# A change to a kernel

A Trainium2 kernel in raw Bass. Each change is traced through the code before it is run; then its result is given, and at the end why.

## The inputs

From the reference program:

~~~python
D_MODEL = 1024
BATCH = 1
SEQ = 512
DEPTH = 2
CHUNK = 64
Q_BLOCK = 128
DSA_Q_BLOCK = 64
ROPE_THETA = 10000.0
HEAD_DIM = 64
LN_EPS = 1e-5
DIFF_HEADS = 4
DIFF_V_DIM = 2 * HEAD_DIM
DSA_HEADS = 8
IDX_HEADS = 4
DSA_TOPK_MAX = 256
IDX_W_SCALE = (IDX_HEADS * HEAD_DIM) ** -0.5
FOX_HEADS = 8
N_BRANCH = 3
BRANCH_WIDTH = 512
N_EXPERTS = 32
N_GROUPS = 4
EXPERTS_PER_GROUP = N_EXPERTS // N_GROUPS
TOP_K = 2
D_EXPERT = 512
MOE_BLOCK = 128
DEEPNORM_ALPHA = (2 * DEPTH) ** 0.25
DEEPNORM_BETA = (8 * DEPTH) ** -0.25
DIFF_QK_WIDTH = DIFF_HEADS * 2 * HEAD_DIM
DIFF_V_WIDTH = DIFF_HEADS * DIFF_V_DIM
DSA_WIDTH = DSA_HEADS * HEAD_DIM
IDX_Q_WIDTH = IDX_HEADS * HEAD_DIM
FOX_WIDTH = FOX_HEADS * HEAD_DIM
IN_SPLITS = (DIFF_QK_WIDTH, DIFF_QK_WIDTH, DIFF_V_WIDTH,
             DSA_WIDTH, DSA_WIDTH, DSA_WIDTH,
             IDX_Q_WIDTH, HEAD_DIM, IDX_HEADS,
             FOX_WIDTH, FOX_WIDTH, FOX_WIDTH, FOX_HEADS,
             N_BRANCH * D_MODEL)
def setup_inputs(seed: int = 0) -> dict:
    key = jax.random.key(seed)
    ks = jax.random.split(key, 20)
    def nrm(k, shape, scale):
        return jax.random.normal(k, shape, jnp.float32) * scale
    x = nrm(ks[0], (BATCH, SEQ, D_MODEL), 1.0)
    offset = jax.random.randint(ks[1], (BATCH, 1), 0, SEQ, dtype=jnp.int32)
    positions = offset + jnp.arange(SEQ, dtype=jnp.int32)[None, :]
    return {
        'x': x,
        'positions': positions,
        'ln_in_g': 1.0 + nrm(ks[2], (D_MODEL,), 0.02),
        'ln_in_b': nrm(ks[3], (D_MODEL,), 0.02),
        'w_in': nrm(ks[4], (DEPTH, D_MODEL, IN_WIDTH), D_MODEL ** -0.5),
        'b_forget': 3.0 + nrm(ks[5], (DEPTH, FOX_HEADS), 0.5),
        'diff_lam': nrm(ks[6], (DEPTH, 4, HEAD_DIM), 0.1),
        'diff_norm_g': 1.0 + nrm(ks[7], (DEPTH, DIFF_V_DIM), 0.02),
        'w_br': nrm(ks[8], (DEPTH, N_BRANCH, BRANCH_WIDTH, D_MODEL),
                    BRANCH_WIDTH ** -0.5 * DEEPNORM_BETA),
        'w_o': nrm(ks[9], (DEPTH, D_MODEL, D_MODEL), D_MODEL ** -0.5 * DEEPNORM_BETA),
        'ln1_g': 1.0 + nrm(ks[10], (DEPTH, D_MODEL), 0.02),
        'ln1_b': nrm(ks[11], (DEPTH, D_MODEL), 0.02),
        'w_router': nrm(ks[12], (D_MODEL, N_EXPERTS), D_MODEL ** -0.5),
        'b_router': nrm(ks[13], (N_EXPERTS,), 0.01),
        'w_gate': nrm(ks[14], (DEPTH, N_EXPERTS, D_MODEL, D_EXPERT), D_MODEL ** -0.5),
        'w_up': nrm(ks[15], (DEPTH, N_EXPERTS, D_MODEL, D_EXPERT), D_MODEL ** -0.5),
        'w_down': nrm(ks[16], (DEPTH, N_EXPERTS, D_EXPERT, D_MODEL),
                      D_EXPERT ** -0.5 * DEEPNORM_BETA),
        'ln2_g': 1.0 + nrm(ks[17], (DEPTH, D_MODEL), 0.02),
        'ln2_b': nrm(ks[18], (DEPTH, D_MODEL), 0.02),
    }
def setup_inputs(seed=0):
    import zlib
    import numpy as np
    out = dict(_drawn_inputs(seed))
    spreads = {}
    factors = {'diff_norm_g': 3.552}
    for name, (base, spread) in spreads.items():
        noise = np.random.default_rng([zlib.crc32(name.encode()), seed]).standard_normal(out[name].shape)
        drawn = base * np.exp(spread * noise) if base else spread * noise
        out[name] = __import__('jax').numpy.asarray(drawn.astype(out[name].dtype))
    for name, factor in factors.items():
        out[name] = (out[name] * factor).astype(out[name].dtype)
    return out
~~~

## The kernel

This version passes the check below. Parts that the changes do not touch are left out, as marked.

~~~python
import math
from contextlib import ExitStack
import numpy as np
import concourse.bass as bass
from concourse import mybir
ALU = mybir.AluOpType
ACT = mybir.ActivationFunctionType
AX = mybir.AxisListType
F32 = mybir.dt.float32
BF16 = mybir.dt.bfloat16
I32 = mybir.dt.int32
F32R = mybir.dt.float32r
U32 = mybir.dt.uint32
P = 128
T = 512
NT = T // P
D = 1024
KD = D // P
DEPTH = 2
# ... lines 20 to 40 left out
PAIRS = 4
NSTEP = PAIRS * NT
Q_ORDER = (0, 3, 1, 2)
CAP = 64
NOV = (2 * T - 1) // CAP
OVQ = (T - 1) // CAP
NBLK = NEXP + NOV
# ... lines 48 to 53 stand in the diff
UNIT = PIECE // 4
# ... lines 55 to 59 left out
    def __init__(self, book, name, sem, turns=NTURN):
        self.book, self.sem, self.turns = book, sem, turns
# ... lines 62 to 64 left out
        book.live[name] = self.n
    def tick(self, key=None, by=1):
        s = self.book.scope
        self.n[s] += by
        if key is not None:
            self.marks[key] = (s, self.n[s])
        return by
# ... lines 72 to 85 left out
    def at(self, key, l=0, i=NTURN - 1):
        s, n = self.marks.get(key, ("pre", 0))
        return self.value(s, n, l, i)
# ... lines 89 to 94 left out
        self.totals, self.marks, self.live, self.where, self.scope = {}, {}, {}, {}, "pre"
# ... lines 96 to 99 left out
class Bank:
    def __init__(self, book, b, tensor, full, read):
        self.t = tensor
        self.full = Signal(book, f"bank{b}", full)
        self.read = read
def trunk(nc, book, ins, out):
# ... lines 106 to 111 left out
    with ExitStack() as ctx:
        def sb(name, shape, dt=F32):
            return ctx.enter_context(nc.sbuf_tensor(name, shape, dt))
        def signal(name, turns=NTURN):
            return Signal(book, name, ctx.enter_context(nc.semaphore(name)), turns)
# ... lines 117 to 122 stand in the diff
        hT_hi, hT_lo = sb("hT_hi", [P, KD, T], F32R), sb("hT_lo", [P, KD, T], F32R)
        w_hi, w_lo = sb("w_hi", [P, 2, UNIT], F32R), sb("w_lo", [P, 2, UNIT], F32R)
        ring = sb("ring", [P, RING, PIECE])
# ... lines 126 to 137 left out
        br = sb("br", [P, NEXP])
# ... lines 139 to 147 left out
        scr = sb("scr", [P, 18176])
        qT = scr[:, 0:2048].rearrange("p (b t) -> p b t", t=T)
        kT = scr[:, 2048:4096].rearrange("p (b t) -> p b t", t=T)
        v = scr[:, 4096:6144].rearrange("p (b t) -> p b t", t=T)
        yT = scr[:, 6144:10240].rearrange("p (b t) -> p b t", t=T)
        iqT = scr[:, 6144:7168].rearrange("p (b t) -> p b t", t=T)
        ikT = scr[:, 7168:7680]
        oT = scr[:, 10240:12288].rearrange("p (b t) -> p b t", t=T)
# ... lines 156 to 162 stand in the diff
        relu = [scr[:, 14336:14848], scr[:, 14848:15360]]
        ffx, ffe = scr[0:8, 15360:15872], scr[0:8, 15872:16384]
        lamv = scr[:, 7680:7936].rearrange("p (a d) -> p a d", d=HD)
        score3 = sb("score3", [P, T])
# ... lines 167 to 196 left out
        both = scr[:, RT + 816:RT + 880].bitcast(BF16).rearrange("p (t e) -> p t e", e=NEXP)
# ... lines 198 to 222 left out
        idle = ctx.enter_context(nc.semaphore("idle"))
# ... lines 224 to 229 left out
        land = [signal(f"land{s}", NTURN - 1) for s in range(XRING)]
# ... lines 231 to 252 left out
        p_ready = signal("p_ready")
# ... lines 254 to 259 stand in the diff
        scattered = signal("scattered")
# ... lines 261 to 280 left out
        pieces = ["idx"]
# ... lines 282 to 288 stand in the diff
            return slots[slot].rearrange("p (k c) -> p k c", k=k0)
        IDX_W, IWT, FFT = 424, 32, 64
        idx_cols = ring[:, in_slot["idx"], 0:KD * IDX_W].rearrange("p (k c) -> p k c", c=IDX_W)
        units = [(name, q) for name in pieces if name[1:] != "br" and name[:2] != "wo" for q in range(4)]
        unit_no = {unit: n for n, unit in enumerate(units)}
# ... lines 294 to 311 left out
        def wait_unit_used(eng, name, q, l):
# ... lines 313 to 315 left out
            else:
                b = book.where.get(key, 0)
                eng.wait_ge(bank[b].full.sem, bank[b].full.at(key, l))
        last_reader = {"wo0": ("m", NT - 1, 1), "wo1": ("m", NT - 1, 1)}
# ... lines 320 to 326 stand in the diff
            return Q_ORDER[n % NT]
        def tok(t):
            return slice(t * P, (t + 1) * P)
        with nc.Block() as block:
            def over_load(sp, one, j, b):
                sp.wait_ge(over_y.sem, over_y.value("over", 0, 0, b))
                alone(sp)
                e = sp.value_load(sched[0:1, bass.ds(j + 1, 1)], min_val=0, max_val=NEXP - 1)
                for s, w in enumerate((w_gate, w_up, w_down)):
                    src = w[one, bass.ds(e, 1)].rearrange("o q p c -> p (o q c)")
                    sp.dma_start(ring[:, s, :], src).then_inc(over_w.sem, over_w.tick(by=16))
                sp.wait_ge(over_y.sem, over_y.value("over", 1, 0, b))
                alone(sp)
            def alone(eng):
                eng.sem_inc(idle, 1)
# ... lines 342 to 345 left out
            def overflow(eng, l, body):
# ... lines 347 to 349 left out
                before = eng.snap(blocks_before[eng.engine], min_val=0, max_val=NOV * DEPTH)
# ... lines 351 to 358 left out
            def _(sp):
                book.scope = "pre"
                sp.dma_start(r1.bitcast(I32), positions[0].partition_broadcast(P)).then_inc(
                    pos_land.sem, pos_land.tick("all", 16))
                sp.dma_start(cf[:, :], c_f32).then_inc(pos_land.sem, pos_land.tick("all", 16))
                sp.dma_start(h[:, :, :], x[0].rearrange("(t p) d -> p t d", p=P)).then_inc(
                    x_land.sem, x_land.tick("all", 16))
                for src, dst in ((c_bf16, cb[:, :]),
# ... lines 367 to 370 left out
                    sp.dma_start(dst, src).then_inc(const_land.sem, const_land.tick("all", 16))
                count_blocks(sp)
                with sp.Fori(0, DEPTH) as l:
                    book.scope = "layer"
                    one = bass.ds(l, 1)
                    def multiplied(key, i=NTURN - 1):
                        b = book.where.get(key, 0)
                        sp.wait_ge(bank[b].full.sem, bank[b].full.at(key, l, i))
                        alone(sp)
                    def released(name):
                        if name in last_reader:
                            multiplied(last_reader[name])
                        else:
                            sp.wait_ge(lo_ready.sem, lo_ready.at((name, 3), l))
# ... lines 385 to 391 stand in the diff
                                    (b_forget[one, :].rearrange("o c -> c o"), b_f[FFT:FFT + 8, :]),
                                    (diff_lam[one].rearrange("o a d -> (o a d)").partition_broadcast(P),
                                     lamv[:, :, :].rearrange("p a d -> p (a d)")),
# ... lines 395 to 402 stand in the diff
                                     (w_in[one, :, COL["ik"]:COL["iw"] + 32].rearrange("o (k p) c -> p (o k) c", p=P),
# ... lines 404 to 406 left out
                        elif name[1:] == "br":
# ... lines 408 to 414 left out
                        for src, dst in parts:
                            sp.dma_start(dst, src).then_inc(land[s].sem, land[s].tick(name, 16))
                    def expert_piece(n, key, e):
                        s, m = expert_slot(n // 3, n % 3), n % 3
                        src = (w_gate, w_up, w_down)[m][one, e].rearrange("o q p c -> p (o q c)")
                        sp.dma_start(slots[s], src).then_inc(land[s].sem, land[s].tick(key, 16))
# ... lines 421 to 428 stand in the diff
                    with sp.Fori(0, NTURN - 1) as i:
                        book.scope = "pair"
                        for n in range(3 * EPT):
                            used(n, i)
                            after = n + XRING
# ... lines 434 to 442 left out
                    sp.wait_ge(got_used.sem, got_used.at(0, l))
                    alone(sp)
            @block.tensor
            def _(pe):
                mm = nc.tensor.matmul
                turn = {"pj": 0, "rope": 0}
                rope_src = {}
                def free(b, l=0, i=0):
                    pe.wait_ge(bank[b].read, bank[b].full.now(l, i))
                def filled(ins, b, key):
                    book.where[key] = b
                    ins.then_inc(bank[b].full.sem, bank[b].full.tick(key))
                def in_sbuf(b, key, l=0, i=NTURN - 1):
                    pe.wait_ge(bank[b].read, bank[b].full.at(key, l, i))
# ... lines 457 to 469 left out
                def split_product(out, a, b, first, last):
                    mm(out, a[0], b[1], start=first, stop=False)
                    mm(out, a[1], b[0], start=False, stop=False)
                    return mm(out, a[0], b[0], start=False, stop=last)
                def unit(name, q, l):
                    pe.wait_ge(lo_ready.sem, lo_ready.at((name, q), l))
                    parts = [unit_part(part, name, q) for part in (w_hi, w_lo)]
                    return lambda k, c=slice(None): [part[:, k, c] for part in parts]
                def hT(k, c=slice(None)):
                    return hT_hi[:, k, c], hT_lo[:, k, c]
                def project(key, l, name, q, b=None):
                    if b is None:
                        b = turn["pj"] % 4
                        turn["pj"] += 1
                    w = unit(name, q, l)
                    free(b, l)
                    for k in range(KD):
                        ins = split_product(bank[b].t, w(k), hT(k), k == 0, k == KD - 1)
                    filled(ins, b, key)
# ... lines 489 to 503 left out
                def landed(name, l):
                    s = in_slot[name]
                    pe.wait_ge(land[s].sem, land[s].at(name, l))
# ... lines 507 to 533 left out
                def queries_keys_values(br, l):
# ... lines 535 to 542 left out
                    first = turn["pj"]
                    turn["pj"] += NT
                    for q in range(4):
                        w = unit(name, q, l)
                        for t in range(NT):
# ... lines 548 to 550 left out
                            for k in range(2):
                                ins = split_product(bank[b].t, hT(2 * q + k, tok(t)), w(k), q + k == 0, q + k == 4)
# ... lines 553 to 555 left out
                            ins.then_inc(unit_used.sem, unit_used.tick((name, q)))
                def attention(br, l):
                    if br == "f":
                        pe.wait_ge(cum_ready.sem, cum_ready.at("cum", l))
                        for t in range(NT):
                            for what in "qk":
                                in_sbuf(book.where[(br + what, t)], (br + what, t), l)
                    else:
                        pe.wait_ge(roped.sem, roped.at((br + "k", KB - 1), l))
                    if br == "s":
                        pe.wait_ge(keep_ready.sem, keep_ready.at("keep", l))
                    for t in range(NT):
                        in_sbuf(book.where[(br + "v", t)], (br + "v", t), l)
                    def scores(n):
                        p, t = n // NT, tile_of(n)
                        W = width(t)
                        part = br != "s" or t == 0
# ... lines 573 to 578 left out
                        for j in range(2):
# ... lines 580 to 586 left out
                            else:
                                ins = mm(o[:, t * P:W], identb, causal_mask if br == "f" else chunk_mask,
                                         start=False, stop=True, skip_group_check=True)
                            filled(ins, b, ("score", br, n, j))
                    def turn_probs(n):
                        t = tile_of(n)
                        pe.wait_ge(p_ready.sem, p_ready.at((br, n), l))
                        for j in range(1 if br == "d" else 2):
                            b = 4 + (n % 2 if br == "d" else j)
                            free(b, l)
                            for k in range(t + 1):
# ... lines 598 to 606 stand in the diff
                            for k in range(t + 1):
                                ins = mm(bank[b].t[:, 0:P], ptb[:, n % 2, k * P:(k + 1) * P], v[:, k, tok(p)],
                                         start=(k == 0), stop=(k == t))
                        else:
                            for j in range(2):
                                in_sbuf(4 + j, ("pt", br, n, j), l)
                                for k in range(t + 1):
                                    ins = mm(bank[b].t[j * HD:(j + 1) * HD, 0:P],
                                             v[:, k, (2 * p + j) * HD:(2 * p + j + 1) * HD],
                                             ptb[:, n % 2, j * 512 + k * P:j * 512 + (k + 1) * P],
# ... lines 617 to 628 stand in the diff
                            values(n - 3)
                        if br == "d" and n >= 4:
# ... lines 631 to 648 stand in the diff
                    landed("wo1", l)
                    for t in range(NT):
                        for half in range(2):
                            b = 4 + (2 * t + half) % 4
                            free(b, l)
# ... lines 654 to 717 left out
                def expert_turn(l, i):
                    def piece_landed(e, m):
                        s, n = expert_slot(e, m), 3 * e + m
                        pe.wait_ge(land[s].sem, land[s].at(("first", n % XRING), l) + i * land[s].total["pair"]
# ... lines 722 to 751 left out
                book.scope = "pre"
# ... lines 753 to 759 stand in the diff
                count_blocks(pe)
                with pe.Fori(0, DEPTH) as l:
                    book.scope = "layer"
                    for b in range(4):
                        pe.wait_ge(bank[b].read, bank[b].full.now(l))
# ... lines 765 to 777 left out
                    for b in range(8):
                        pe.wait_ge(bank[b].read, bank[b].full.now(l))
# ... lines 780 to 782 left out
            def _(act):
                rope_n = [0]
                split = [0]
                def filled(b, key, l=0, i=NTURN - 1):
                    act.wait_ge(bank[b].full.sem, bank[b].full.at(key, l, i))
                def in_sbuf(b, key, l=0, i=NTURN - 1):
                    act.wait_ge(bank[b].read, bank[b].full.at(key, l, i))
                def copy(dst, b, src, scale=1.0):
                    nc.scalar.activation(dst, src, ACT.Copy, scale=scale).then_inc(bank[b].read, 1)
# ... lines 792 to 799 left out
                def split_to(last, l):
                    while split[0] <= unit_no[last]:
                        name, q = units[split[0]]
                        s = in_slot[name]
                        act.wait_ge(land[s].sem, land[s].at(name, l))
                        if split[0] >= 2:
                            wait_unit_used(act, *units[split[0] - 2], l)
                        nc.scalar.activation(unit_part(w_hi, name, q), raw_unit(name, q), ACT.Copy).then_inc(
                            hi_ready.sem, hi_ready.tick((name, q)))
                        split[0] += 1
                def take_z(key, l, scale=1.0, after=None):
# ... lines 811 to 816 left out
                    copy(z[r % 2], b, bank[b].t, scale)
                def take_projections(br, l):
# ... lines 819 to 825 stand in the diff
                            split_to(units[unit_no[key] + 1], l)
                            sc = SCALE if what == "q" else 1.0
                            if br == "f":
                                b = book.where.get(key, 0)
# ... lines 830 to 833 left out
                    split_to((br + "v", 3), l)
                    for t in range(NT):
                        b = book.where.get((br + "v", t), 0)
                        filled(b, (br + "v", t), l)
# ... lines 838 to 843 stand in the diff
                            act.wait_ge(max_ready.sem, max_ready.at((br, n), l))
                            if n >= 2:
                                for j in range(1 if br == "d" else 2):
                                    filled(4 + (n % 2 if br == "d" else j), ("pt", br, n - 2, j), l)
                            for j in range(2):
                                b = 2 * (n % 2) + j
# ... lines 850 to 865 stand in the diff
                                                     accum_out=ssq[m % 2]).then_inc(ssq_ready.sem, ssq_ready.tick(m))
                            else:
# ... lines 868 to 886 stand in the diff
                nc.scalar.activation(cos, z[1], ACT.Sin).then_inc(act_seq.sem, act_seq.tick("trig"))
                take_hT("ln0")
                act.wait_ge(const_land.sem, const_land.at("all"))
                nc.scalar.activation(wr_hi[:, 0:KD * NEXP], wr, ACT.Copy).then_inc(wr_hi_ready.sem, wr_hi_ready.tick("wr"))
                count_blocks(act)
                with act.Fori(0, DEPTH) as l:
# ... lines 893 to 902 left out
                    for t in range(1, NT):
                        for hd in range(IDX_H):
# ... lines 905 to 907 left out
                            nc.scalar.activation(relu[m % 2][:, 0:width(t)], bank[hd].t[:, 0:width(t)],
                                                 ACT.Relu).then_inc(bank[hd].read, 1)
# ... lines 910 to 922 left out
                    nc.scalar.activation(affT, bank[4].t[0:NEXP, :], ACT.Sigmoid).then_inc(
# ... lines 924 to 954 left out
            def _(dve):
# ... lines 956 to 960 left out
                def filled(b, key, l=0, i=NTURN - 1):
                    dve.wait_ge(bank[b].full.sem, bank[b].full.at(key, l, i))
                def in_sbuf(b, key, l=0, i=NTURN - 1):
                    dve.wait_ge(bank[b].read, bank[b].full.at(key, l, i))
                def split_to(last, l):
                    while split[0] <= unit_no[last]:
                        name, q = units[split[0]]
                        dve.wait_ge(hi_ready.sem, hi_ready.at((name, q), l))
                        V.tensor_tensor(unit_part(w_lo, name, q), raw_unit(name, q),
                                        unit_part(w_hi, name, q).bitcast(F32), ALU.subtract).then_inc(
                            lo_ready.sem, lo_ready.tick((name, q)))
                        split[0] += 1
                def take_hT(key, t, l):
                    for half in range(2):
                        b = 2 * (t % 2) + half
                        dst = slice(4 * half, 4 * half + 4), tok(t)
                        dve.wait_ge(hT_hi_ready.sem, hT_hi_ready.at((key, t, half), l))
                        V.tensor_tensor(hT_lo[:, dst[0], dst[1]], bank[b].t.rearrange("p (k c) -> p k c", c=P),
                                        hT_hi[:, dst[0], dst[1]].bitcast(F32), ALU.subtract).then_inc(bank[b].read, 1)
                def layer_norm(key, l, source):
# ... lines 981 to 989 left out
                    def normalise(t):
# ... lines 991 to 995 left out
                        V.scalar_tensor_tensor(h[:, t, :], h[:, t, :], rstd[:, t:t + 1], ln_b,
                                               ALU.mult, ALU.add).then_inc(h_ready.sem, h_ready.tick((key, t)))
# ... lines 998 to 1005 left out
                def rope(r, key, src_key, dst, l):
                    zb = book.where.get(src_key, 0)
                    in_sbuf(zb, src_key, l)
                    V.tensor_tensor(r1, z[r % 2], cos, ALU.mult).then_inc(dve_seq.sem, dve_seq.tick())
                    b = 4 + r % 2
                    filled(b, ("rope", r), l)
                    V.tensor_tensor(r2, bank[b].t, sin, ALU.mult).then_inc(bank[b].read, 1)
                    dve.wait_ge(dve_seq.sem, dve_seq.now(l))
                    in_sbuf(b, ("rope", r), l)
                    V.tensor_tensor(dst, r1, r2, ALU.add).then_inc(roped.sem, roped.tick(("n", r)))
# ... lines 1016 to 1032 left out
                def forget_sums(l):
                    in_sbuf(book.where.get("iwff", 0), "iwff", l)
                    V.scalar_tensor_tensor(ffe, ffx, -1.0, ffx, ALU.mult, ALU.min).then_inc(
# ... lines 1036 to 1041 left out
                    for part in range(3):
# ... lines 1043 to 1046 left out
                        V.tensor_copy(c_parts[32 * part:32 * part + 8, :], c_part).then_inc(
                            cum_ready.sem, cum_ready.tick("cum"))
                        dve.wait_ge(cum_ready.sem, cum_ready.now(l))
                def pick_keys(l, n, last):
                    for m in range(n, last):
                        t, r = 1 + m // (TOPK // 8), m % (TOPK // 8)
                        alone(dve)
                        link(V.max(top8, score[t]), l)
                        alone(dve)
                        link(V.match_replace(score[t], top8, score[t], TAKEN), l)
                        if r == TOPK // 8 - 1:
                            V.tensor_scalar(keep[:, (t - 1) * T:(t - 1) * T + width(t)], score[t], 0.5 * TAKEN, NEG,
                                            ALU.is_gt, ALU.mult).then_inc(keep_ready.sem, keep_ready.tick("keep"))
                def lambdas(l):
                    dve.wait_ge(lam_exp.sem, lam_exp.at("lam", l))
                    link(V.tensor_tensor(lamw[:, 6:7], lamw[:, 5:6], lamw[:, 4:5], ALU.subtract), l)
                    V.tensor_tensor(neg_lam, lamw[:, 6:7], laminit[:, 0:1], ALU.subtract).then_inc(
# ... lines 1064 to 1069 stand in the diff
                        filled(b, ("score", br, n, 0), l)
                        filled(b + 1, ("score", br, n, 1), l)
                        V.tensor_reduce(neg_max[n % 2], ps[:, b:b + 2, 0:W], AX.X, ALU.max, negate=True).then_inc(
                            max_ready.sem, max_ready.tick((br, n)))
                    def normalise(n):
# ... lines 1075 to 1081 left out
                        if br == "d":
                            link(V.tensor_tensor(rcl[n % 2], r[:, 1:2], neg_lam, ALU.mult), l)
                            link(V.tensor_scalar(pb[1], pb[1], rcl[n % 2], None, ALU.mult), l)
                            V.scalar_tensor_tensor(pb[0], pb[0], r[:, 0:1], pb[1], ALU.mult, ALU.add).then_inc(
                                p_ready.sem, p_ready.tick((br, n)))
                        else:
                            for j in range(2):
                                V.tensor_scalar(pb[j], pb[j], r[:, j:j + 1], None, ALU.mult).then_inc(
                                    p_ready.sem, p_ready.tick((br, n)))
                    def take_probs(n):
# ... lines 1092 to 1101 stand in the diff
                                               ALU.mult).then_inc(bank[b].read, 1)
                    for n in range(NSTEP + 3):
                        if n < NSTEP:
                            row_max(n)
                        if 1 <= n < NSTEP + 1:
                            normalise(n - 1)
                        if br != "d" and 2 <= n < NSTEP + 2:
# ... lines 1109 to 1133 stand in the diff
                            b = 4 + (2 * t + half) % 4
                            filled(b, ("m", t, half), l)
                            hh = h[:, t, half * 512:(half + 1) * 512]
                            V.scalar_tensor_tensor(hh, hh, ALPHA, bank[b].t, ALU.mult, ALU.add).then_inc(
# ... lines 1138 to 1140 left out
                def route(l):
# ... lines 1142 to 1146 left out
                    V.tensor_copy(aff, bank[6].t[:, 0:P].rearrange("p (t e) -> p t e", e=NEXP)).then_inc(bank[6].read, 1)
# ... lines 1148 to 1202 left out
                    V.tensor_copy(cum, bank[5].t[:, P:P + NEXP]).then_inc(bank[5].read, 1)
# ... lines 1204 to 1236 left out
                def combine(l):
                    def source(t):
# ... lines 1239 to 1242 left out
                        V.scalar_tensor_tensor(h[:, t, :], got[t][1], wts_keep[:, 1, t:t + 1], h[:, t, :],
                                               ALU.mult, ALU.add).then_inc(got_used.sem, got_used.tick(t))
# ... lines 1245 to 1264 left out
                V.tensor_tensor(wr_lo[:, 0:KD * NEXP], wr, wr_hi[:, 0:KD * NEXP].bitcast(F32), ALU.subtract).then_inc(
                    wr_ready.sem, wr_ready.tick("wr"))
                for part in (wr_hi, wr_lo):
                    V.memset(part[:, KD * NEXP:WRW].bitcast(F32), 0.0).then_inc(wr_ready.sem, wr_ready.tick("wr"))
# ... lines 1269 to 1272 left out
                with dve.Fori(0, DEPTH) as l:
# ... lines 1274 to 1281 left out
                    V.tensor_scalar(iwT, bank[b_iw].t[IWT:IWT + IDX_H, :], (IDX_H * HD) ** -0.5, None,
                                    ALU.mult).then_inc(iwT_ready.sem, iwT_ready.tick("iwT"))
# ... lines 1284 to 1293 left out
                    link(V.tensor_tensor(pairs[:, :, 0, :], pairs[:, :, 0, :], pairs[:, :, 1, :], ALU.mult), l)
                    V.tensor_reduce(lamw[:, 2:4], pairs[:, :, 0, :], AX.X, ALU.add).then_inc(
                        lam_prod.sem, lam_prod.tick("lam"))
# ... lines 1297 to 1303 stand in the diff
                        if br_ != "f":
                            for what, dst in (("q", qT), ("k", kT)):
                                for n in range(KB):
                                    split_to(units[unit_no[br_ + what, n] + 2], l)
# ... lines 1308 to 1314 left out
                    def rows(e, i=0):
                        n = e % 2
                        filled(n, ("x", e), l, i)
                        V.tensor_copy(xT[n], bank[n].t.rearrange("p (k c) -> p k c", c=C)).then_inc(bank[n].read, 1)
                    rows(0)
                    with dve.Fori(0, NTURN) as i:
                        book.scope = "pair"
                        def hidden(e):
# ... lines 1323 to 1325 left out
                            V.tensor_tensor(hid[n], act_g[n], bank[b].t[C:2 * C, :], ALU.mult).then_inc(bank[b].read, 1)
# ... lines 1327 to 1339 left out
                    def over_block(j, b):
# ... lines 1341 to 1344 left out
                        V.tensor_tensor(hid[0], act_g[0], bank[2].t[C:2 * C, :], ALU.mult).then_inc(
# ... lines 1346 to 1354 left out
            def _(pool):
# ... lines 1356 to 1381 left out
                alone(pool)
# ... lines 1383 to 1389 stand in the diff
                for dst in (x_rows, y_rows[NEXP * C:, :]):
                    n, rest = divmod(dst.shape[0], P)
                    pool.dma_start(dst[0:n * P, :].rearrange("(n p) d -> p n d", p=P),
                                   zero_row.unsqueeze(1).to_broadcast([P, n, D])).then_inc(
                        zero_land.sem, zero_land.tick("all", 16))
                    if rest:
                        pool.dma_start(dst[n * P:, :], zero_row[0:rest, :]).then_inc(
                            zero_land.sem, zero_land.tick("all", 16))
                count_blocks(pool)
                with pool.Fori(0, DEPTH) as l:
                    book.scope = "layer"
                    for n in range(NSTEP):
                        pool.wait_ge(ssq_ready.sem, ssq_ready.at(n, l))
                        alone(pool)
                        G.tensor_scalar(rms_t[n % 2], ssq[n % 2], 1.0 / P, EPS, ALU.mult, ALU.add).then_inc(
                            pool_seq.sem, pool_seq.tick())
                        pool.wait_ge(pool_seq.sem, pool_seq.now(l))
                        alone(pool)
# ... lines 1408 to 1414 stand in the diff
                    inverse_roots("ln1", l)
# ... lines 1416 to 1431 left out
                    with pool.Fori(0, NTURN) as i:
# ... lines 1433 to 1438 left out
                        def store(e):
                            n = e % 2
                            pool.wait_ge(bank[6 + n].read, bank[6 + n].full.at(("y", e), l, i))
# ... lines 1442 to 1495 left out
    for part in range(3):
# ... lines 1497 to 1515 left out
    book = Book()
# ... lines 1517 to 1526 left out
~~~

## The check

Each version is built for the chip and then run in the instruction-level simulator with its race detector on. The run must end, and the outputs must be finite and agree with the reference within bounds. A version can fail by a data race, a semaphore race, a deadlock, NaN or inf, wrong values, a read of memory that it has not written, or a refusal by the build. The simulator fills memory that was never written with NaN and refuses most reads of bytes that still belong to an earlier tile.

## Change 1, to the kernel above

~~~diff
--- before.py
+++ after.py
@@ -48,6 +48,7 @@
 EPT = 4
 NTURN = NEXP // EPT
 RING = 4
+MRING = 3
 XRING = RING + 2
 PIECE = 4096
 CROWS = 72
@@ -117,6 +118,10 @@
         ps = ctx.enter_context(nc.psum_tensor("ps", [P, 8, 512], F32))
         bank = [Bank(book, b, ps[:, b, :], ctx.enter_context(nc.semaphore(f"bank{b}_full")),
                      ctx.enter_context(nc.semaphore(f"bank{b}_read"))) for b in range(8)]
+        OB = 8
+        bank += [Bank(book, OB + n, ps[:, 7, n * 256:(n + 1) * 256],
+                      ctx.enter_context(nc.semaphore(f"bank{OB + n}_full")),
+                      ctx.enter_context(nc.semaphore(f"bank{OB + n}_read"))) for n in range(2)]
         h = sb("h", [P, NT, D])
         with nc.sbuf_tensor("xslot", [P, XRING - RING, PIECE], F32) as xslot:
             pass
@@ -156,7 +161,7 @@
         pbuf = scr[:, 12288:14336].rearrange("p (n j k) -> p n j k", n=2, j=2)
         z = [scr[:, 12288:12800], scr[:, 12800:13312]]
         r1, r2 = scr[:, 13312:13824], scr[:, 13824:14336]
-        gate = [scr[:, 12288:12800], scr[:, 12800:13312]]
+        gate = ring[:, MRING, :].rearrange("p (c t) -> p c t", t=T)
         prod = scr[:, 13312:13824]
         ptb = scr[:, 14336:16384].rearrange("p (n w) -> p n w", n=2)
         wr = scr[:, 14336:14336 + KD * NEXP]
@@ -254,6 +259,7 @@
         ssq_ready = signal("ssq_ready")
         rms_ready = signal("rms_ready")
         y_ready = signal("y_ready")
+        gate_ready = signal("gate_ready")
         aff_ready = signal("aff_ready")
         hot_ready = signal("hot_ready")
         slot_ready = signal("slot_ready")
@@ -282,7 +288,7 @@
         for b in BRANCHES:
             pieces += [b + "q", b + "k", b + "v", b + "g0", b + "g1", b + "br"]
         pieces += ["wo0", "wo1"]
-        in_slot = {name: n % RING for n, name in enumerate(pieces)}
+        in_slot = {name: n % MRING for n, name in enumerate(pieces)}
         slots = [ring[:, s, :] for s in range(RING)]
         slots += [xslot[:, s, :] for s in range(XRING - RING)]
         def cols(slot, k0=KD):
@@ -320,7 +326,7 @@
         for b in BRANCHES:
             last_reader[b + "br"] = ("br", b, KD - 1)
         def expert_slot(e, m):
-            return (1, 2, 3, 0, 4, 5)[(3 * e + m) % XRING]
+            return (0, MRING, 1, 2, 4, 5)[(3 * e + m) % XRING]
         def width(t):
             return (t + 1) * P
         def tile_of(n):
@@ -385,7 +391,7 @@
                             alone(sp)
                     for n, name in enumerate(pieces):
                         s = in_slot[name]
-                        if n == RING:
+                        if n == MRING:
                             sp.wait_ge(h_ready.sem, h_ready.start(l))
                             alone(sp)
                             for src, dst in (
@@ -395,8 +401,8 @@
                                     (c_lam[one, :].rearrange("o c -> (o c)").partition_broadcast(P), laminit[:, :]),
                                     (diff_norm_g[one, :].rearrange("o c -> (o c)").partition_broadcast(P), norm_g[:, :])):
                                 sp.dma_start(dst, src).then_inc(small_land.sem, small_land.tick("all", 16))
-                        if n >= RING:
-                            released(pieces[n - RING])
+                        if n >= MRING:
+                            released(pieces[n - MRING])
                         if name == "idx":
                             parts = [(w_in[one, :, COL["iq"]:COL["iw"]].rearrange("o (k p) c -> p (o k) c", p=P),
                                       idx_cols[:, :, 0:320]),
@@ -421,8 +427,11 @@
                     def used(n, i=NTURN - 1):
                         multiplied(("y", n // 3) if n % 3 == 2 else ("gu", n // 3), i)
                     for n in range(XRING):
-                        if n < RING:
+                        if expert_slot(n // 3, n % 3) < MRING:
                             released([p_ for p_ in pieces if in_slot[p_] == expert_slot(n // 3, n % 3)][-1])
+                        elif n < RING:
+                            sp.wait_ge(y_ready.sem, y_ready.at("y", l))
+                            alone(sp)
                         else:
                             multiplied("router")
                         expert_piece(n, ("first", n), slice(n // 3, n // 3 + 1))
@@ -598,9 +607,18 @@
                                 ins = nc.tensor.transpose(bank[b].t[:, k * P:(k + 1) * P],
                                                           pbuf[:, n % 2, j, k * P:(k + 1) * P], ident)
                             filled(ins, b, ("pt", br, n, j))
+                    def gate_half(n):
+                        c, part = divmod(n, 2)
+                        w = unit(br + "g" + str(c // 4), c % 4, l)
+                        if part == 0:
+                            free(6, l)
+                        for k in range(part * KD // 2, (part + 1) * KD // 2):
+                            ins = split_product(bank[6].t, w(k), hT(k), k == 0, k == KD - 1)
+                        if part:
+                            filled(ins, 6, ("g", br, c))
                     def values(n):
                         p, t = n // NT, tile_of(n)
-                        b = 6 + n % 2
+                        b = OB + n % 2
                         free(b, l)
                         if br == "d":
                             in_sbuf(4 + n % 2, ("pt", br, n, 0), l)
@@ -617,12 +635,13 @@
                                              start=(k == 0), stop=(k == t))
                         filled(ins, b, ("o", br, n))
                     def turn_normed(n):
-                        b = 6 + n % 2
+                        b = OB + n % 2
                         free(b, l)
                         filled(nc.tensor.transpose(bank[b].t[:, 0:P], onorm[n % 2], ident), b, ("on", n))
                     for n in range(NSTEP + 4):
                         if n < NSTEP:
                             scores(n)
+                            gate_half(n)
                         if 2 <= n < NSTEP + 2:
                             turn_probs(n - 2)
                         if 3 <= n < NSTEP + 3:
@@ -631,18 +650,16 @@
                             turn_normed(n - 4)
                 def gated_output(br, l):
                     for n in (NSTEP - 2, NSTEP - 1):
-                        b = 6 + n % 2
+                        b = OB + n % 2
                         in_sbuf(b, ("on", n) if br == "d" else ("o", br, n), l)
                     landed(br + "br", l)
                     wb = cols(in_slot[br + "br"], KB)
                     for c in range(KD):
-                        b = c % 2
-                        project(("g", br, c), l, br + "g" + str(c // 4), c % 4, b)
-                        free(2 + b, l)
+                        free(c % 4, l)
                         for k in range(KB):
-                            ins = mm(bank[2 + b].t, wb[:, k, c * P:(c + 1) * P], oT[:, k, :], start=(k == 0),
+                            ins = mm(bank[c % 4].t, wb[:, k, c * P:(c + 1) * P], oT[:, k, :], start=(k == 0),
                                      stop=(k == KB - 1))
-                        filled(ins, 2 + b, ("br", br, c))
+                        filled(ins, c % 4, ("br", br, c))
                 def output(l):
                     pe.wait_ge(y_ready.sem, y_ready.at("y", l))
                     landed("wo0", l)
@@ -753,7 +770,7 @@
                 pe.wait_ge(const_land.sem, const_land.at("all"))
                 transpose_h("ln0")
                 pe.wait_ge(wr_ready.sem, wr_ready.at("wr"))
-                for b in range(4, 8):
+                for b in range(4, OB + 2):
                     pe.sem_inc(bank[b].full.sem, bank[b].full.tick())
                     pe.sem_inc(bank[b].read, 1)
                 pe.sem_inc(over_y.sem, over_y.tick())
@@ -819,7 +836,7 @@
                     if br != "f":
                         for c in (KD - 2, KD - 1):
                             before = BRANCHES[BRANCHES.index(br) - 1]
-                            in_sbuf(2 + c % 2, ("br", before, c), l)
+                            in_sbuf(c % 4, ("br", before, c), l)
                     for what in "qk":
                         for n in range(KB):
                             key = (br + what, n)
@@ -838,6 +855,7 @@
                         copy(v[:, t, :], b, bank[b].t)
                     split_to((br + "g0", 1), l)
                 def attention(br, l):
+                    first = unit_no[br + "g0", 0]
                     for n in range(NSTEP + 4):
                         if n < NSTEP:
                             W = width(tile_of(n))
@@ -850,16 +868,19 @@
                                 nc.scalar.activation(pbuf[:, n % 2, j, 0:W], bank[b].t[:, 0:W], ACT.Exp,
                                                      bias=neg_max[n % 2][:, j:j + 1],
                                                      accum_out=psum_row[n % 2][:, j:j + 1]).then_inc(bank[b].read, 1)
+                            if n % 2:
+                                filled(6, ("g", br, n // 2), l)
+                                copy(gate[:, n // 2, :], 6, bank[6].t)
                         if 2 <= n < NSTEP + 2:
                             m = n - 2
                             b = 4 + (m % 2 if br == "d" else 0)
                             filled(b, ("pt", br, m, 0), l)
                             if m >= 2:
-                                filled(6 + m % 2, ("o", br, m - 2), l)
+                                filled(OB + m % 2, ("o", br, m - 2), l)
                             copy(ptb[:, m % 2, 0:width(tile_of(m))], b, bank[b].t[:, 0:width(tile_of(m))])
                         if 3 <= n < NSTEP + 3:
                             m = n - 3
-                            b = 6 + m % 2
+                            b = OB + m % 2
                             filled(b, ("o", br, m), l)
                             if br == "d":
                                 nc.scalar.activation(bank[b].t[:, P:2 * P], bank[b].t[:, 0:P], ACT.Square,
@@ -868,19 +889,20 @@
                                 copy(oT[:, m // NT, tok(tile_of(m))], b, bank[b].t[:, 0:P])
                         if br == "d" and n >= 4:
                             m = n - 4
-                            b = 6 + m % 2
+                            b = OB + m % 2
                             filled(b, ("on", m), l)
                             copy(oT[:, m // NT, tok(tile_of(m))], b, bank[b].t[:, 0:P])
+                        if n < NSTEP and n % 2:
+                            split_to(units[first + min(n // 2 + 2, KD - 1)], l)
                 def gates(br, l):
                     first = unit_no[br + "g0", 0]
+                    in_sbuf(6, ("g", br, KD - 1), l)
+                    alone(act)
                     for c in range(KD):
-                        b = c % 2
-                        split_to(units[min(first + c + 1, len(units) - 1)], l)
-                        filled(b, ("g", br, c), l)
-                        if c >= 2:
-                            in_sbuf(2 + b, ("br", br, c - 2), l)
-                        nc.scalar.activation(gate[b], bank[b].t, ACT.Sigmoid).then_inc(bank[b].read, 1)
-                    split_to(units[min(first + KD + 1, len(units) - 1)], l)
+                        nc.scalar.activation(gate[:, c, :], gate[:, c, :], ACT.Sigmoid).then_inc(
+                            gate_ready.sem, gate_ready.tick((br, c)))
+                        if c in (1, 3):
+                            split_to(units[min(first + KD + c // 2, len(units) - 1)], l)
                 book.scope = "pre"
                 act.wait_ge(angle_ready.sem, angle_ready.at("angles"))
                 nc.scalar.activation(sin, z[0], ACT.Sin).then_inc(act_seq.sem, act_seq.tick())
@@ -1064,6 +1086,7 @@
                         dve_seq.sem, dve_seq.tick())
                     link(V.tensor_scalar(norm_g[:, :], norm_g[:, :], laminit[:, 1:2], None, ALU.mult), l)
                 def attention(br, l):
+                    first = unit_no[br + "g0", 0]
                     def row_max(n):
                         W = width(tile_of(n))
                         b = 2 * (n % 2)
@@ -1092,10 +1115,10 @@
                         W = width(tile_of(n))
                         filled(5, ("pt", br, n, 1), l)
                         if n >= 2:
-                            filled(6 + n % 2, ("o", br, n - 2), l)
+                            filled(OB + n % 2, ("o", br, n - 2), l)
                         V.tensor_copy(ptb[:, n % 2, 512:512 + W], bank[5].t[:, 0:W]).then_inc(bank[5].read, 1)
                     def head_norm(n):
-                        b = 6 + n % 2
+                        b = OB + n % 2
                         dve.wait_ge(rms_ready.sem, rms_ready.at(n, l))
                         filled(b, ("o", br, n), l)
                         V.scalar_tensor_tensor(onorm[n % 2], bank[b].t[:, 0:P], rms[n % 2], norm_g[:, :], ALU.mult,
@@ -1109,25 +1132,27 @@
                             take_probs(n - 2)
                         if br == "d" and n >= 3:
                             head_norm(n - 3)
+                        if 2 <= n < NSTEP and n % 2 == 0:
+                            split_to(units[first + min(n // 2 + 1, KD - 1)], l)
                 def gated_sum(br, l):
                     if br == BRANCHES[0]:
                         dve.wait_ge(zero_land.sem, zero_land.at("all"))
                     first = unit_no[br + "g0", 0]
                     for c in range(KD):
-                        b = c % 2
-                        split_to(units[min(first + c + 1, len(units) - 1)], l)
+                        b = c % 4
                         if br == "f":
-                            pick_keys(l, 24 + 3 * c, 27 + 3 * c)
-                        in_sbuf(b, ("g", br, c), l)
-                        filled(2 + b, ("br", br, c), l)
+                            pick_keys(l, 32 + 2 * c, 34 + 2 * c)
+                        dve.wait_ge(gate_ready.sem, gate_ready.at((br, c), l))
+                        filled(b, ("br", br, c), l)
                         dst = yT[:, c, :] if br == BRANCHES[0] else prod
-                        V.tensor_tensor(dst, gate[b], bank[2 + b].t, ALU.mult).then_inc(bank[2 + b].read, 1)
-                        in_sbuf(2 + b, ("br", br, c), l)
+                        V.tensor_tensor(dst, gate[:, c, :], bank[b].t, ALU.mult).then_inc(bank[b].read, 1)
+                        in_sbuf(b, ("br", br, c), l)
                         if br != BRANCHES[0]:
                             V.tensor_tensor(yT[:, c, :], yT[:, c, :], prod, ALU.add).then_inc(
                                 y_ready.sem, y_ready.tick("y"))
                             dve.wait_ge(y_ready.sem, y_ready.now(l))
-                    split_to(units[min(first + KD + 1, len(units) - 1)], l)
+                        if c in (2, 4):
+                            split_to(units[min(first + KD + c // 2 - 1, len(units) - 1)], l)
                 def mixer_rows(l):
                     def source(t):
                         for half in range(2):
@@ -1297,7 +1322,7 @@
                     forget_sums(l)
                     lambdas(l)
                     for m in range(12):
-                        pick_keys(l, 2 * m, 2 * m + 2)
+                        pick_keys(l, 8 * m // 3, 8 * (m + 1) // 3)
                         split_to(units[unit_no["fq", 2] + m], l)
                     r = 3
                     for br_ in BRANCHES:
@@ -1383,7 +1408,7 @@
                 pool.wait_ge(const_land.sem, const_land.at("all"))
                 alone(pool)
                 inverse_roots("ln0")
-                pool.wait_ge(land[RING - 1].sem, land[RING - 1].at(pieces[RING - 1]))
+                pool.wait_ge(land[MRING - 1].sem, land[MRING - 1].at(pieces[MRING - 1]))
                 alone(pool)
                 G.memset(zero_row, 0.0).then_inc(pool_seq.sem, pool_seq.tick())
                 pool.wait_ge(pool_seq.sem, pool_seq.now())
@@ -1408,7 +1433,7 @@
                         G.tensor_tensor(rms[n % 2], rms_t[n % 2], m_half, ALU.pow).then_inc(
                             rms_ready.sem, rms_ready.tick(n))
                     for n in (NSTEP - 2, NSTEP - 1):
-                        b = 6 + n % 2
+                        b = OB + n % 2
                         pool.wait_ge(bank[b].full.sem, bank[b].full.at(("o", "s", n), l))
                         alone(pool)
                     norm_params("ln1", ln1_g, ln1_b, l)
~~~

### Trace

1. Hunks in order.
- `MRING = 3`: new constant.
- `bank` gains entries 8 and 9: `ps[:, 7, 0:256]` and `ps[:, 7, 256:512]`, each with its own full and read semaphores.
- `gate` moves from `scr` to `ring[:, 3, :]`, shape [P, 8, 512].
- New signal `gate_ready`.
- `in_slot` is now `n % 3`.
- `expert_slot` order becomes (0, 3, 1, 2, 4, 5).
- SP: small loads at `n == 3`, release distance 3; the first expert load into slot 3 waits on `y_ready`.
- PE: new `gate_half` accumulates into bank 6; `values` and `turn_normed` move to `OB + n % 2`; `gated_output` uses banks `c % 4` and drops `project`.
- PE priming loop covers entries 4 to 9.
- ACT: `take_projections` waits on `c % 4`; attention copies bank 6 to `gate`, uses OB entries, splits gate units; `gates` applies Sigmoid in place.
- DVE: OB entries, `split_to` in attention, `gated_sum` waits on `gate_ready`, `pick_keys` ranges change.
- Pool: waits on `land[2]` and on the OB entries.

2. Space and shapes. `PIECE = 4096` is 8 x 512, so `gate` fills ring slot 3 exactly. No tensor is added. Five semaphores are added, against the 256 on the core, of which some are reserved. Each OB entry is 256 fp32 wide; the widest use is `bank[b].t[:, P:2 * P]`, columns 128 to 255, which fits. All new operands are SBUF or PSUM on PE, ACT and DVE, which is legal.

3. Physical bank 7. Entries 8 and 9 are the two halves of one 2 KiB bank, on all 128 partitions. Before the change `6 + n % 2` named two physical banks. The Trainium skill, "PSUM — Partial Sum Buffer", states that two engines on the same bank and quadrant at once raise a collision error even at disjoint columns, and that guards must be by bank and quadrant, not by address. The question is whether a PE write to one half is ordered against a read of the other half.

4. Branch "f" or "s", by hand. PE `values(m)` at loop trip `n = m + 3`: `free(b, l)` with `b = 8 + m % 2` waits `bank[b].read >= bank[b].full.now`, that is for the reader of `("o", br, m - 2)`. ACT at trip `m + 3` runs `filled(b, ("o", br, m), l)` and `copy(oT[...], b, bank[b].t[:, 0:P])`.
- `values(0)` at PE trip 3 writes columns 0 to 127 of bank 7. ACT copies them at its trip 3.
- `values(1)` at PE trip 4 writes columns 256 to 383. Its waits: `free(9)`, met by the priming or the earlier branch, and `in_sbuf(4 + j, ("pt", br, 1, j), l)`.
- The `("pt", br, 1, 0)` copy is issued at ACT trip 3, in the block before the copy of `("o", br, 0)`. So this wait covers the instruction ahead of the bank 7 read, not the read itself.

5. Could the earlier PE work of trip 4 close the gap? PE trip 4 runs `scores(4)`, `gate_half(4)`, `turn_probs(2)`, then `values(1)`.
- `scores(4)`: its waits are in lines left out; banks 0 and 1 were last read by the Exp of ACT trip 2.
- `gate_half(4)`: `c = 2`, `part = 0`. `unit` waits `lo_ready` for gate unit 2; `free(6)` waits for the copy of gate 1 at ACT trip 3, which precedes the bank 7 read.
- Gate unit 2: ACT's `split_to(units[first + min(n // 2 + 2, 7)])` at trip 1 reaches `first + 2`; DVE at trip 2 reaches `first + 2`. This ties PE trip 4 to the end of ACT trip 1 only.
- `turn_probs(2)` waits `p_ready` for step 2, from DVE trip 3 `normalise(2)`, whose waits are partly left out; the data it needs is the Exp of ACT trip 2. `free(4)` waits the `("pt", br, 1, 0)` copy of ACT trip 3, again ahead of the bank 7 read.
No printed wait of PE trip 4 reaches ACT's read of entry 8 at trip 3. The PE write to entry 9 and that ACT read are unordered in one bank and the same quadrants.

6. Tail. `values(15)` at PE trip 18 writes entry 9 after `free(9)` (reader of step 13) and the `("pt", br, 15, j)` copies. ACT trip 17 issues the `("pt", br, 15, 0)` copy first and then reads entry 8 for step 14. DVE's `take_probs(15)` waits `filled(OB + 1, ("o", br, 13))`, a PE event. With `n >= NSTEP` no score or gate wait is left, so the gap stands here too.

7. Branch "d". ACT's Square writes and reads bank 7, DVE's `head_norm` reads `bank[b].t[:, 0:P]`, PE's `turn_normed` writes. `head_norm(m)` waits on `rms_ready` and `filled` of its own entry; a PE write into the other entry is guarded only by that entry's `read`. The same unordered pairs arise, now with DVE as a third engine.

8. Written-bits. `start=(k == 0)` in `values` clears the bits of all of bank 7 on the written quadrants. The Trainium skill, "TensorE: Matmul & The Clock Gate", states that matmuls start and complete in program order, so each group ends before the next begins, and a clear leaves data intact. Bank 6 holds one group across trips `2c` and `2c + 1`; no printed matmul targets bank 6 in between. Accumulation stays sound.

9. Deadlock over gate units. Unit `first + c` reuses the buffer of `first + c - 2`. ACT at trip 1 splits `first + 2` after `wait_unit_used` on gate 0, whose key is `("g", br, 0)` if the left-out lines map it so; PE fills it at trip 1. DVE at trip 2 follows, PE needs it at trip 4. At trip 11 ACT reaches `first + 7`; PE needs it at trip 14. Piece `g1` (units 4 to 7) waits for `released` of the piece three back, `k`, already split. The `br` piece waits for `v`. No cycle shows.

10. `gate` in SBUF. ACT writes `gate[:, n // 2, :]` at odd trips 1 to 15, covering 0 to 7. `gates` waits `in_sbuf(6, ("g", br, 7), l)` before the Sigmoids; DVE waits `gate_ready`. The next branch's first copy follows `in_sbuf(c % 4, ("br", before, c))` for `c` 6 and 7, incremented by DVE's reads of `gate`. SP's load into slot 3 (`n = 1`) waits the last `y_ready`, after the final read. In the next layer the slot's expert weights must be consumed before the first gate copy; the deciding lines are left out.

11. Counts. `pick_keys` covers 0 to 32 in the first loop (`8 * 12 // 3 = 32`) and 32 to 48 in `gated_sum`; before it was 0 to 24 and 24 to 48. The total is unchanged. Expert slots 0, 1, 2 are released by their last pieces. Pool's `pieces[2]` sits in slot 2, matching `land[2]`.

12. Weighing. The build should accept the kernel, and no deadlock or unwritten read shows in the printed lines. Steps 4 to 7 give a PE write and an ACT or DVE access to physical bank 7 that no semaphore orders, from the second `values` of the first attention onward. The bytes are disjoint, so a pass remains possible only if conflicts are judged by address; the check names bank conflicts among data races. The forecast is a PSUM bank conflict on bank 7.

Verdict before the run: it fails with a data race (chance of passing: 14 in 100).

### Result

The version failed with a data race.

~~~text
PsumBankConflict: PSUM bank conflict (core 0): PE WRITE(ps) and the earlier Activation READ(ps) both use PSUM bank 7, partitions 0-31, and nothing orders them: the earlier instruction is Activation instruction #73 and engine PE is only synchronized with Activation instructions through #72.
Prior Instruction I-5184 : ACT Activation wait:S[bank8_full]>=R[Activation_tmp_5181] out=[dt.float32@scr_set+10240:[[18176, 128], [1, 128]]] in=[dt.float32@ps_set+3584:[[4096, 128], [1, 128]], 0, 1, 0] func=ActivationFunctionType.Copy  update:S[bank8_read]++1
Current Instruction I-1335 :  PE Matmult wait:S[bank4_read]>=R[PE_tmp_1323] out=[dt.float32@ps_set+3840:[[4096, 64], [1, 128]]] in=[dt.float32@scr_set+15360:[[18176, 128], [1, 128]], dt.float32@scr_set+4096:[[18176, 128], [1, 64]]] start_tensor_calc=True stop_tensor_calc=False tile_size=(128, 64) tile_position=(0, 0) 
~~~

## Trying a fix

Step 4 found this fault. ACT #73, I-5184, copies entry 8 (`ps_set+3584`); PE I-1335 writes entry 9 (`ps_set+3840`), the other half of bank 7, synchronized only through #72. `values` and `turn_normed` must each wait for both halves' readers.

~~~diff
--- before.py
+++ after.py
@@ -620,5 +620,6 @@
                         p, t = n // NT, tile_of(n)
                         b = OB + n % 2
-                        free(b, l)
+                        for half in range(2):
+                            free(OB + half, l)
                         if br == "d":
                             in_sbuf(4 + n % 2, ("pt", br, n, 0), l)
@@ -637,5 +638,6 @@
                     def turn_normed(n):
                         b = OB + n % 2
-                        free(b, l)
+                        for half in range(2):
+                            free(OB + half, l)
                         filled(nc.tensor.transpose(bank[b].t[:, 0:P], onorm[n % 2], ident), b, ("on", n))
                     for n in range(NSTEP + 4):
~~~

Each PE group in bank 7 now follows the last read of both halves, so one fill is outstanding at a time; that also keeps ACT and DVE apart. The new risk is deadlock in branch "d": `turn_normed(m - 1)` waits for `head_norm(m)`, whose Square needs only `values(m)`, issued earlier in the same PE trip, so no cycle shows. A second fault in slot 3 or the left-out lines may still surface, but a pass is likelier. Chance of passing: 77 in 100.

The patched version passed the check.

The pass confirms that the two added waits close the conflict and that the "d" order does not deadlock in the simulator; the patched version was not run on a chip. Every access that conflicts in bank 7 is now ordered, so the patch cures the fault. It gives up filling one half while the other is read. The forecast's "needs only `values(m)`" holds for the wait printed just before the Square, but ACT's trip first waits for `max_ready` and for the `("g", ...)` and `("pt", ...)` fills, and `head_norm` then waits for `rms_ready`; the deadlock argument left these out.

## Why change 1 failed

The rule is in the Trainium skill, "PSUM — Partial Sum Buffer": two engines must be kept apart by bank and quadrant, even at disjoint columns. By that page an overlap on a chip raises a collision error and readers mostly get wrong data (not run). Before the change each of the two entries was a whole physical bank, so `free(b, l)` on that entry's `read` covered every column that the other engines could be using.

The trace in hindsight. Steps 3 and 4 decided it. One clause of step 12 is false: the printed check lists data races but does not name bank conflicts among them. Step 5 rested on left-out waits in `scores` and `normalise`; the message settles it, since PE is synchronized only through #72. It also settles step 12's doubt: conflicts are judged by bank. Steps 9 and 10 rested on left-out lines; the patched version keeps the places of `gate_half`, the `gate` copy and the `split_to` calls and shows no deadlock or race there, in the simulator only and with the added waits in force. Step 7's pairs for "d" were not reached in the failing run; the patched version orders them with the same two waits, and neither wait was tested alone.

To carry over. When a change splits one PSUM bank into column ranges with separate semaphores, check that every two accesses to that bank by different engines in the same 32-partition quadrant are ordered, reads included, whichever columns they touch. Here that meant that each matmul or transpose write must wait for the readers of both ranges, not only of its own.
